# A change to a kernel

A Trainium2 kernel in Tile for eight cores. Each change is traced through the code before it is run; then its result is given, and at the end why.

## The inputs

From the reference program:

~~~python
D_MODEL = 1024
BATCH = 1
SEQ = 256
DEPTH = 2
N_MIXERS = 2
SSM_EXPAND = 2
D_INNER = SSM_EXPAND * D_MODEL
HEAD_DIM = 64
N_SSM_HEADS = D_INNER // HEAD_DIM
N_GROUPS = 4
HEADS_PER_GROUP = N_SSM_HEADS // N_GROUPS
D_STATE = 128
SSM_CONV = 4
CONV_DIM = D_INNER + 2 * N_GROUPS * D_STATE
IN_PROJ_DIM = 2 * D_INNER + 2 * N_GROUPS * D_STATE + N_SSM_HEADS
CHUNK = 128
CF_KERNEL = 31
N_MEM = 256
XA_HEADS = 4
XA_HEAD_DIM = D_MODEL // XA_HEADS
D_FF = 2816
FFN_CONV = 3
EPS = 1e-6
kernel_name = "hybrid_ssd_conformer_memxattn_convffn"
_first_inputs = setup_float32
_narrow_inputs = setup_float32
~~~

The reference program's inputs, by name, type and shape, before any split over the cores:

~~~text
x: bfloat16 [1, 256, 1024]
mem: bfloat16 [1, 256, 1024]
norm_g: bfloat16 [2, 6, 1024]
ssm_in_w: bfloat16 [1, 1024, 5152]
ssm_conv_w: bfloat16 [1, 4, 3072]
ssm_conv_b: bfloat16 [1, 3072]
ssm_dt_bias: bfloat16 [1, 32]
ssm_A_log: bfloat16 [1, 32]
ssm_D: bfloat16 [1, 32]
ssm_norm_g: bfloat16 [1, 2048]
ssm_out_w: bfloat16 [1, 2048, 1024]
cf_pw1_w: bfloat16 [1, 1024, 2048]
cf_pw1_b: bfloat16 [1, 2048]
cf_dw_w: bfloat16 [1, 31, 1024]
cf_dw_b: bfloat16 [1, 1024]
cf_ln_g: bfloat16 [1, 1024]
cf_ln_b: bfloat16 [1, 1024]
cf_pw2_w: bfloat16 [1, 1024, 1024]
cf_pw2_b: bfloat16 [1, 1024]
xa_mem_g: bfloat16 [2, 1024]
xa_q_w: bfloat16 [2, 1024, 1024]
xa_kv_w: bfloat16 [2, 1024, 2048]
xa_o_w: bfloat16 [2, 1024, 1024]
ffn_in_w: bfloat16 [2, 1024, 5632]
ffn_conv_w: bfloat16 [2, 3, 5632]
ffn_conv_b: bfloat16 [2, 5632]
ffn_out_w: bfloat16 [2, 2816, 1024]
~~~

## The kernel

This version passes the check below. Parts that the changes do not touch are left out, as marked.

~~~python
from concourse import mybir
import concourse.bass as bass
AF = mybir.ActivationFunctionType
ALU = mybir.AluOpType
AX = mybir.AxisListType
BF = mybir.dt.bfloat16
F32 = mybir.dt.float32
I32 = mybir.dt.int32
ALL8 = ("core_a", "core_b", "hbm")
D = 1024
EPS = 1e-6
T = 128
KT = 8
LOOK = 0.2
PRIO = {'fp0': 2, 'sx10': 0.3, 'piece': 0.1, 'xprep0': 1.5, 'wk': 0.45, 'fold0': 1.5, 'fold1': 2, 'cfp': 0.3, 'sx11': 0.6, 'fp1': 0.45, 'PT1': 0.25, 'p51': 0.3, 'PT3': 1, 'kT0': 0.2, 'wqT': 0.25, 'p21': 0, 'memr1': 0.25, 'z0': 0.1, 'p50': 0.2, 'norms': -0.05, 'p10': 0.2, 'sx00': 0.3, 'p60': 0.3, 'p11': 0.45, 'v1': 0.6, 'xback1': 1, 'wqf': 0.15, 'WK0': 0.3, 'E01': 0.4, 'sx01': 1, 'xup': 0.1, 'R2': 0.1, 'p61': 0, 'v0': 0.45, 'kT1': 2, 'E00': 0, 'mem1': 2, 'foldc': 0.2, 'xT0': 0.05, 'xprep1': 2, 'mem0': 2, 'xback0': 1.5, 'memr0': 0.6, 'p30': 0, 'ssmc': 0.3, 'mscale': 0.6, 'xT1': 1, 'p41': 0.15, 'E11': 0, 'p20': 0.05, 'p40': 0.2, 'p00': 0.1, 'p01': 0.2, 'z1': 2, 'decay': 0.1}
class Chain:
    def __init__(self, gen, ready, prio, name):
        self.gen, self.ready, self.prio, self.name = gen, ready, prio, name
        self.prev = ready
        self.req = None
        self.at = None
class Order:
    LAT = {"P": 0.2, "D": 0.1, "A": 0.15, "G": 0.1, "S": 0.0}
    def __init__(self, bank, banks, exchange, load, t0):
        self.bank, self.exchange, self.load = bank, exchange, load
        self.free = [0.0] * banks
        self.eng = dict.fromkeys("PDAGS", t0)
        self.dma = t0
        self.events = {}
        self.chains = []
        self.cur = None
        self.t0 = t0
        self.cols = {}
        self.past = []
    def idle(self, want):
        t = self.eng["P"] + 0.03
        n, i = 0, len(self.past)
        while i and n < want:
            i -= 1
            n += self.past[i][1]
        return t if n < want else max(t, self.past[i][0] + 3.413)
    def pe(self, start, cost):
        tick = int(start / 3.413)
        return cost if self.cols.get(tick - 1, 0) >= 3060 else cost * 1.55
    def spawn(self, gen, prio=0, name=""):
        prio = PRIO.get(name, prio)
        t = self.cur.ready if self.cur else self.t0
        c = Chain(gen, t, prio, name)
        old, self.cur = self.cur, c
        c.req = next(gen, None)
        self.cur = old
        if c.req is not None:
            self.chains.append(c)
    def fire(self, key, at=None):
        self.events[key] = self.cur.ready if at is None else at
    def release(self, n=1):
        for _ in range(n):
            self.free.append(self.cur.ready)
    def _step(self, c, value):
        self.cur = c
        try:
            c.req = c.gen.send(value)
        except StopIteration:
            self.chains.remove(c)
        self.cur = None
    def _settle(self):
        moved = True
        while moved:
            moved = False
            for c in sorted(self.chains, key=lambda c: (c.prio, c.ready)):
# ... lines 71 to 78 left out
                elif r[0] == "acq":
                    if len(self.free) > (0 if c.prio < 0.5 else 2):
                        self.free.sort()
                        c.ready = max(c.ready, self.free.pop(0))
                        c.prev = c.ready
                        c.at = None
                        self._step(c, self.bank())
                        moved = True
    def run(self):
        while True:
# ... lines 89 to 92 left out
            for c in self.chains:
# ... lines 94 to 96 left out
                if r[0] == "warm":
                    cand.append((self.idle(r[1]), 9, "P", r[2], c))
                elif r[0] == "ag":
                    cand.append((max(c.ready, self.eng["G"]), c.prio, "G", 0.06, c))
                elif r[0] == "load":
                    cand.append((max(c.ready, self.eng["S"], self.dma - r[2]), c.prio, "S", 0.37, c))
                else:
                    costs = r[1] if isinstance(r[1], tuple) else (r[1],) * len(r[0])
                    base = c.prev if len(r) > 2 else c.ready
                    if len(r) == 2 and c.at and c.at[0] == r[0]:
                        base = max(c.at[1], base - self.LAT[r[0]] + 0.02)
                    if r[0] == "P":
                        costs = (self.pe(max(base, self.eng["P"]), costs[0]),)
                    best = min((max(base, self.eng[e]) + k, max(base, self.eng[e]), e, k)
                               for e, k in zip(r[0], costs))
                    cand.append((best[1], c.prio, best[2], best[3], c))
            if not cand:
                raise RuntimeError("stuck: " + str([(c.name, c.req) for c in self.chains]))
            cand.sort(key=lambda x: (x[0], x[1]))
            pick = None
            for x in cand:
                if 0 < x[1] and any(m[2] == x[2] and m[1] < x[1] and m[0] < x[0] + min(x[3] - 0.1, LOOK) for m in cand):
                    continue
                pick = x
                break
            start, prio, e, cost, c = pick or cand[0]
            r = c.req
            fin = start + cost
            self.eng[e] = fin
            c.prev = c.prev if len(r) > 2 and r[0] not in ("ag", "load") else c.ready
            c.ready = max(c.ready, fin + self.LAT[e]) if len(r) > 2 else fin + self.LAT[e]
            c.at = (e, fin)
            if e == "P":
                tick = int(fin / 3.413)
                n = 1860 * r[1] if r[0] == "P" else 512
                self.cols[tick] = self.cols.get(tick, 0) + n
                self.past.append((fin, n))
            if r[0] == "ag":
                self.dma = max(self.dma, fin + 0.3) + r[2] * 0.0057
                self.events["ag", r[1]] = self.dma + 0.8
                self.exchange(r[1])
                self._step(c, None)
            elif r[0] == "load":
                self.dma = max(self.dma, fin) + r[1]
                self.events["ld", r[3]] = self.dma + (1.2 if r[2] > 1 else 2.5)
                self._step(c, None)
            elif r[0] == "warm":
                self._step(c, None)
            else:
                self._step(c, e)
def input_shard_spec():
    return {
        "ssm_out_w": (None, None, ALL8),
        "cf_pw2_w": (None, None, ALL8),
        "xa_o_w": (None, None, ALL8),
        "ffn_out_w": (None, None, ALL8),
        "cf_pw2_b": (None, ALL8),
        "cf_ln_g": (None, ALL8),
        "cf_ln_b": (None, ALL8),
        "cf_dw_b": (None, ALL8),
# ... lines 157 to 162 left out
def kernel(tc, ins, outs):
    nc = tc.nc
    last = {}
    class Eng:
        def __init__(self, e, key):
            self._e, self._k = e, key
        def __getattr__(self, name):
            f = getattr(self._e, name)
            def call(*a, **k):
                r = f(*a, **k)
                last[self._k] = r
                return r
            return call
    V, S, P, PE = (Eng(e, k) for e, k in
                   ((nc.vector, "D"), (nc.scalar, "A"), (nc.gpsimd, "G"), (nc.tensor, "P")))
    out = outs[0]
    pid_sp = nc.sync.partition_id()
    pid_pe = nc.tensor.partition_id()
    half_off = (pid_pe % 2) * 128
    with tc.sbuf_pool(name="w", bufs=1) as W, tc.sbuf_pool(name="k", bufs=2) as K, \
            tc.psum_pool(name="ps", bufs=1) as PS:
        early = tc.sbuf_pool(name="early", bufs=1)
        EA = early.__enter__()
        late = []
        def wt(shape, name, dt=BF):
            return W.tile(shape, dt, name=name)
        def ea(shape, name, dt=BF):
            return EA.tile(shape, dt, name=name)
        def la(shape, name, dt=BF):
            return late[0].tile(shape, dt, name=name)
        def psum():
            return PS.tile([128, 512], F32, name="bank", tag="bank", bufs=8)
        def tmp(shape, name, dt=BF, bufs=1):
            return K.tile(shape, dt, name=name, tag=name, bufs=bufs)
        def mm(o, l, r, start, stop):
            PE.matmul(o, l, r, start=start, stop=stop)
        S.preload_act_table_set("natural_log_exp_and_others")
        RMn = ea([128, 128], "RMn")
        RM1 = ea([128, 128], "RM1")
# ... lines 202 to 204 left out
        dtb = wt([128, 4], "dtb")
        alog = wt([128, 4], "alog")
        dsk = wt([128, 4], "dsk")
        Wx = ea([128, KT, 4, 128], "Wx")
        Wz = ea([128, KT, 256], "Wz")
# ... lines 210 to 280 left out
        def bank_of(n):
            if n[0] in "mt":
                return f"{n[0]}{int(n[1]) % 3}{n[2]}"
            if n[0] == "c":
                return f"f0{n[1]}0"
            if n == "v1":
                return "yg0"
            return f"{n[0]}0{n[2:]}" if n[0] in "pf" else n
        size = {}
        for n, f in shapes.items():
            size[bank_of(n)] = max(f, size.get(bank_of(n), 0))
        evb = {n: wt([128, 8, f], "ev_" + n) for n, f in size.items()}
        ev = {n: evb[bank_of(n)][:, :, 0:f] for n, f in shapes.items()}
        pay = {n: wt([128, f], "pay_" + n) for n, f in shapes.items()}
        PTn = wt([128, 96], "PTn", F32)
        PT1 = wt([128, 40], "PT1", F32)
        PT3 = wt([128, 71], "PT3", F32)
        S0 = [wt([128, 1], f"S0_{t}", F32) for t in range(2)]
        g2c = wt([128, 6, 2], "g2c")
        xT = wt([128, KT, 256], "xT")
        xo = wt([128, 256], "xo", F32)
        hT = ea([128, KT, 256], "hT")
        negA = wt([128, 4], "negA", F32)
        dt = wt([128, 2, 4], "dt", F32)
# ... lines 305 to 317 left out
        V0 = wt([128, 2, 128], "V0")
        KT0 = wt([128, 2, 256], "KT0")
        ptl = wt([128, 4], "ptl", F32)
        ptd = wt([128, 31], "ptd", F32)
        dg_f = wt([128, 18, 128], "dg_f")
        with tc.collective(replica_groups=[list(range(8))], shared_outs=[e[:] for e in evb.values()],
                           sems=len(ev)) as cc, tc.manual_schedule():
            sem_of = {n: cc.sems[i] for i, n in enumerate(ev)}
            def gather(n):
                inc = cc.remote_dma_broadcast_einops(ev[n].bitcast(I32), pay[n][:].bitcast(I32), remote_sem=sem_of[n],
                                                     repeat="R p f -> S p R f")
                cc.wait_inc(sem_of[n], inc, acquire=[ev[n]])
            sch = Order(psum, 8, gather, None, 9.0)
            rel, fire, spawn = sch.release, sch.fire, sch.spawn
            sch.cur = Chain(None, 12.5, 0, "")
            for k in ("RMn", "dtb", "alog", "c4", "dsk"):
                fire(("ld", k))
            sch.cur = None
            def rsq(o, i):
                P.tensor_tensor(o, i, nhalf[:], ALU.pow)
            def bf(b):
                return b[:].bitcast(BF)
            ssm_in = ins["ssm_in_w"][0].rearrange("(k p) f -> p k f", p=128)
            grp = (pid_sp // 2) * 128
            cw = ins["ssm_conv_w"][0]
            cb = ins["ssm_conv_b"]
            pw1 = ins["cf_pw1_w"][0].rearrange("(k p) f -> p k f", p=128)
            def dma(o, i):
                r = nc.sync.dma_start(out=o, in_=i)
                if paced[0]:
                    tc.add_manual_dep(r.ins, last["D"].ins.name, mybir.DependencyInfo(
                        mybir.DependencyClass.Sync, mybir.DependencyReason.DATA), reason="pace")
            paced = [False]
            def L(key, cost, o, i, ahead=0.1):
                yield "load", cost, ahead, key
                dma(o, i)
            def LK(key, cost, o, i, ahead=0.1, parts=4):
                n = 8 // parts
                for q in range(parts):
                    ks = slice(q * n, q * n + n)
                    yield "load", cost / parts, ahead, (key if q == parts - 1 else (key, q))
                    dma(o[:, ks], i[:, ks])
            def kv(l):
                return ins["xa_kv_w"][l].rearrange("(k p) f -> p k f", p=128)
            def load_ffn_in(l):
                fi = ins["ffn_in_w"][l].rearrange("(k p) f -> p k f", p=128)
                for h, w in enumerate((Wg, Wu)):
                    yield from LK((f"Wgu{h}", l), 2.2, w[:, :, 0:352], fi[:, :, bass.ds(pid_sp * 352 + 2816 * h, 352)])
            def load_ffn_out(l):
                fo = ins["ffn_out_w"][l].rearrange("(r q) f -> q r f", q=352)
                wf = Wf[:].rearrange("p (r j) f -> p r j f", j=3)
                for j in range(3):
                    n = 128 if j < 2 else 96
                    yield from LK(("Wf", l, j), 1.5, wf[0:n, :, j, :], fo[j * 128:j * 128 + n])
            def load_kv(l, ahead):
                wq = ins["xa_q_w"][l].rearrange("(k p) f -> p k f", p=128)
                n = 2 if l == 0 else 4
                yield from LK(("Wv", l), 1.5, Wv[l], kv(l)[:, :, bass.ds(pid_sp * 128 + 1024, 128)], ahead, n)
                yield from LK(("Wk", l), 1.6, Wk[l], kv(l)[:, :, bass.ds((pid_sp // 2) * 256, 256)], ahead, n)
                yield from LK(("Wq", l), 1.6, Wq[l], wq, ahead, n)
            def load_o(l):
                wo = ins["xa_o_w"][l].rearrange("(k p) f -> p k f", p=128)
                yield from LK(("Wo", l), 1.5, Wo[l], wo)
            def loads():
                for t in range(2):
                    yield from L(("x", t), 0.8, xin[:, t, :], ins["x"][0, t * T:(t + 1) * T, :], 50)
                yield from L("Wdt", 0.45, Wdt[:], ssm_in[:, :, bass.ds(pid_sp * 4 + 5120, 4)], 50)
                yield from L("Wx0", 1.55, Wx[:, :, 0:2, :].rearrange("p k j f -> p k (j f)"),
                             ssm_in[:, :, bass.ds(pid_sp * 256 + 2048, 256)], 50)
                yield from L("c0", 0.02, RM1[0:8, :], cw[:, bass.ds(pid_sp * 256, 256)].rearrange("t (j p) -> j t p", j=2), 50)
                yield from L("c1", 0.02, RM1[8:16, :], cw[:, 2048:3072].rearrange("t (j q) -> j t q", j=2)[:, :, bass.ds(grp, 128)], 50)
                ng = ins["norm_g"][:, :, :].rearrange("l (s two) d -> two (l s) d", two=2)[1]
                yield from L("c2", 0.02, RM1[16:22, :], ng[:, bass.ds(pid_sp * 128, 128)], 50)
                yield from L("c3", 0.02, RM1[22:24, :], ins["ssm_norm_g"][0, bass.ds(pid_sp * 256, 256)].rearrange("(j p) -> j p", j=2), 50)
                yield from L("Wx1", 1.5, Wx[:, :, 2, :], ssm_in[:, :, bass.ds(grp + 4096, 128)], 50)
                yield from L("Wx2", 1.5, Wx[:, :, 3, :], ssm_in[:, :, bass.ds(grp + 4608, 128)], 50)
                yield from L("cb0", 0.02, brow[0:1, 0:256], cb[:, bass.ds(pid_sp * 256, 256)], 50)
                yield from L("cb1", 0.02, brow[0:1, 256:512].rearrange("a (j q) -> a j q", j=2),
                             cb[:, 2048:3072].rearrange("a (j q) -> a j q", j=2)[:, :, bass.ds(grp, 128)], 50)
                yield from L("Wz", 1.55, Wz[:], ssm_in[:, :, bass.ds(pid_sp * 256, 256)], 50)
                for t in range(2):
                    yield from L(("mem", t), 0.8, memin[:, t, :], ins["mem"][0, t * T:(t + 1) * T, :], 50)
                yield from load_kv(0, 50)
                so = ins["ssm_out_w"][0].rearrange("(k p) f -> p k f", p=128)
                for q in range(4):
                    yield from L(("Wso", q), 0.75, Wso[:, q * 4:q * 4 + 4, :], so[:, q * 4:q * 4 + 4, :], 50)
                cwf = ins["ffn_conv_w"][:, :, :].rearrange("l t (h q) -> l h t q", h=2)
                for j in range(3):
                    n = 128 if j < 2 else 96
                    for l_ in range(2):
                        r0 = 35 + j * 12 + l_ * 6
                        yield from L(("fc", j, l_), 0.02, RM3[r0:r0 + 6, 0:n],
                                     cwf[l_][:, :, bass.ds(pid_sp * 352 + j * 128, n)], 50)
                cbf = ins["ffn_conv_b"][:, :].rearrange("l (h q) -> l h q", h=2)
                yield from L("fb", 0.02, brow[0:1, 512:2048].rearrange("a (l h q) -> a l h q", l=2, h=2)[:, :, :, 0:352],
                             cbf[:, :, bass.ds(pid_sp * 352, 352)].unsqueeze(0), 50)
                yield from L("p0", 0.04, RM3[0:31, :], ins["cf_dw_w"][0], 50)
                yield from L("p2", 0.02, RM3[33:34, :], ins["cf_ln_g"][:, :], 50)
                yield from L("p3", 0.02, RM3[34:35, :], ins["cf_ln_b"][:, :], 50)
                yield from L("p1", 0.02, RM3[31:33, :],
                             ins["cf_pw1_b"][0].rearrange("(h q) -> h q", h=2)[:, bass.ds(pid_sp * 128, 128)], 50)
                yield from L("p4", 0.02, brow[0:1, 2048:2176], ins["cf_dw_b"][:, :], 50)
                yield from L("p5", 0.02, brow[0:1, 2176:2304], ins["cf_pw2_b"][:, :], 50)
                paced[0] = True
                yield from load_o(0)
                yield from load_ffn_in(0)
                yield from load_ffn_out(0)
                yield "wait", ("zproj", 0), ("zproj", 1), ("xo", -1, 0), ("xo", -1, 1), ("x", -1, 0)
                Wa, Wt, Wp2 = Wcf
                p2w = ins["cf_pw2_w"][0].rearrange("(k p) f -> p k f", p=128)
                yield from LK("Wa", 1.5, Wa, pw1[:, :, bass.ds(pid_sp * 128, 128)])
                yield from LK("Wt", 1.5, Wt, pw1[:, :, bass.ds(pid_sp * 128 + 1024, 128)])
                yield from load_kv(1, 0.1)
                yield from load_o(1)
                yield from LK("Wp2", 1.5, Wp2, p2w)
                yield from L("g5", 0.1, g5r[:], ins["norm_g"][1, 5:6, bass.ds(pid_sp * 128, 128)].to_broadcast([128, 128]))
                yield "wait", ("ffin", 0, 0), ("ffin", 0, 1)
                yield from load_ffn_in(1)
                yield "wait", ("ffout", 0, 0), ("ffout", 0, 1)
                yield from load_ffn_out(1)
            def warm():
                b = yield "acq",
                while True:
                    yield "warm", 3800, 0.13
                    mm(b[:, 0:256], ones[:], filler[:], True, True)
            def cols(key, RM, PT, n, deps):
                yield ("wait", *[("ld", d) for d in deps])
                b = yield "acq",
                yield "P", 0.1
                PE.transpose(bf(b)[:, 0:n], RM[0:n, :], ident[0:n, 0:n])
                yield "D", 0.15
                V.tensor_copy(PT[:], bf(b)[:, 0:n])
                rel()
                fire(key)
            def gcol(l, s, k):
                c = (l * 6 + s) * 8 + k
                return PTn[:, c:c + 1]
            def scale_on(e, o, i, col):
                if e == "A":
                    S.activation(o, i, AF.Copy, scale=col)
                else:
                    V.tensor_scalar(o, i, col, None, ALU.mult)
            def diag_chain(key, dst, colf, n, engs="GA"):
                for i in range(n):
                    e = yield engs, tuple({"A": 0.3, "D": 0.16, "G": 0.27}[q] for q in engs)
                    if e == "G":
                        P.affine_select(out=dst()[:, i, :], in_=colf(i).to_broadcast([128, 128]),
                                        compare_op=ALU.is_equal, fill=0.0, base=0, pattern=[[-1, 128]],
                                        channel_multiplier=1)
                    else:
                        scale_on(e, dst()[:, i, :], ident[:], colf(i))
                fire(key)
            def row(t, name, col):
                b = yield "acq",
                yield "P", 0.25
                mm(b[:, 0:128], col.to_broadcast([128, 128]), identf[:], True, True)
                yield "A", 0.2
                r = tmp([128, 128], f"{name}_{t}")
                S.copy(r[:], b[:, 0:128])
                rel()
                return r
            R2 = [None, None]
            rs0 = [None, None]
            def x_prep(t):
                ts = slice(t * T, (t + 1) * T)
                yield "wait", ("ld", ("x", t))
                yield "A", 1.0
                junk = tmp([128, D], "junk")
# ... lines 486 to 491 left out
                rs0[t] = r
                R2[t] = yield from row(t, "R2", r[:])
                fire(("R2s", t))
            def x_T(t):
                ts = slice(t * T, (t + 1) * T)
                yield "wait", ("ld", ("x", t)), "PTn"
                b = yield "acq",
                yield "P", 0.8
# ... lines 500 to 502 left out
                for h in range(2):
                    ks = slice(h * 4, h * 4 + 4)
                    yield "D", 0.6
                    V.tensor_tensor(hT[:, ks, ts], pv[:, ks], PTn[:, h * 4:h * 4 + 4].unsqueeze(2).to_broadcast([128, 4, 128]), ALU.mult)
                fire(("hT", t))
                yield "A", 0.95
                S.copy(xT[:, :, ts], pv)
# ... lines 510 to 512 left out
                yield "P", 0.1
                mm(b[:, 0:128], xin[:, t, bass.ds(pid_pe * 128, 128)], ident[:], True, True)
                yield "A", 0.2
                S.copy(xo[:, ts], b[:, 0:128])
# ... lines 517 to 519 left out
            def decay():
                yield "wait", ("ld", "alog"), ("ld", "dtb"), ("ld", "Wdt"), ("hT", 0), ("hT", 1), ("R2s", 0), ("R2s", 1)
                yield "A", 0.1
                S.activation(negA[:], alog[:], AF.Exp)
                b = yield "acq",
                yield "P", 0.5
                for t in range(2):
                    for k in range(KT):
                        mm(b[:, t * 4:t * 4 + 4], hT[:, k, t * T:(t + 1) * T], Wdt[:, k, :], k == 0, k == KT - 1)
                yield "D", 0.4
                V.tensor_scalar(negA[:], negA[:], -1.0, None, ALU.mult)
                for t in range(2):
                    V.scalar_tensor_tensor(xb[:, t, :], b[:, t * 4:t * 4 + 4], rs0[t][:], dtb[:], ALU.mult, ALU.add)
                rel()
                V.scalar_tensor_tensor(ab[:], xb[:], -1.0, xb[:], ALU.mult, ALU.max)
                yield "A", 0.35
                S.activation(ab[:], ab[:], AF.Exp, scale=-1.0)
                S.activation(ab[:], ab[:], AF.Ln, bias=1.0)
                S.preload_act_table_set("exp_and_others")
                sch.eng["A"] += 1.3
                yield "D", 0.6
                V.scalar_tensor_tensor(dt[:], xb[:], 0.0, ab[:], ALU.max, ALU.add)
                V.tensor_tensor(dA[:], dt[:], negA[:].unsqueeze(1).to_broadcast([128, 2, 4]), ALU.mult)
                V.tensor_copy(dhl[:, 0, :, :], dA[:])
                V.tensor_scalar(dts[:], dt[:], 0.125, None, ALU.mult)
                fire("dts")
                b = yield "acq",
                yield "P", 0.15
                mm(b[:, 0:8], tri[:], dhl[:, 0, :, :].rearrange("p a b -> p (a b)"), True, True)
                mm(b[:, 8:12], ones[:], dhl[:, 0, 0, :], True, True)
                yield "D", 0.2
                V.tensor_scalar(ncs[:, 0:2, :], b[:, 0:8].rearrange("p (a b) -> p a b", a=2), -1.0, None, ALU.mult)
                V.tensor_tensor(ncs[:, 2, :], b[:, 8:12], ncs[:, 0, :], ALU.add)
                rel()
                for (tj, ti) in ((0, 0), (1, 1), (0, 1)):
                    spawn(decay_block(tj, ti), 0, f"E{tj}{ti}")
# ... lines 556 to 573 left out
            def ssm_consts():
                yield "wait", ("ld", "dsk")
                yield "D", 0.5
                V.tensor_scalar(dskh[:], dsk[:], 0.5, None, ALU.mult)
                for j in range(2):
                    V.tensor_tensor(dgD[:, j, :].rearrange("p (h q) -> p h q", h=2),
                                    ident[:].rearrange("p (h q) -> p h q", h=2),
                                    dskh[:, 2 * j:2 * j + 2].unsqueeze(2).to_broadcast([128, 2, 64]), ALU.mult)
                yield "wait", "PT1"
                yield "D", 0.2
                V.memset(g2c[:], 1.0 / D)
                V.scalar_tensor_tensor(g2c[:, :, 1], PT1[:, 16:22], 1.0 / D, PT1[:, 16:22], ALU.mult, ALU.mult)
                fire("g2c")
                yield from diag_chain("dg_ssm", lambda: dg_ssm, lambda i: PT1[:, i:i + 1], 16, "GD")
            def post_col(b):
                return PT1[:, 16 + b:17 + b]
            xdt, bcs, sqy = [None, None], [None, None], [None, None]
            def ssm_z(t):
                ts = slice(t * T, (t + 1) * T)
                yield "wait", ("hT", t), ("ld", "Wz"), ("R2s", t), "PT1"
                b = yield "acq",
                pz = b[:, 0:256].rearrange("p (m i) -> p m i", m=2)
                for m in range(2):
                    yield "P", 0.55
                    for k in range(KT):
                        mm(pz[:, m, :], Wz[:, k, m * 128:(m + 1) * 128], hT[:, k, ts], k == 0, k == KT - 1)
                fire(("zproj", t))
                yield "D", 0.35
                zs = tmp([128, 2, 128], f"zs{t}")
                V.tensor_tensor(zs[:], pz, R2[t][:].unsqueeze(1).to_broadcast([128, 2, 128]), ALU.mult)
                rel()
                yield "A", 0.3
                tz = tmp([128, 2, 128], f"tz{t}")
                S.activation(tz[:], zs[:], AF.Tanh, scale=0.5)
                yield "D", 0.35
                sz = tmp([128, 2, 128], f"sz{t}")
                V.scalar_tensor_tensor(sz[:], tz[:], 1.0, zs[:], ALU.add, ALU.mult)
                fire(("sz", t))
                szs[t] = sz
            szs = [None, None]
            def ssm(t):
                ts = slice(t * T, (t + 1) * T)
                yield "wait", ("hT", t), ("ld", "Wx0")
                b = yield "acq",
                pu = b[:].rearrange("p (m i) -> p m i", m=4)
                for m in range(4):
                    if m > 1:
                        yield "wait", ("ld", f"Wx{m - 1}")
                    yield "P", 0.55
                    for k in range(KT):
                        mm(pu[:, m, :], Wx[:, k, m, :], hT[:, k, ts], k == 0, k == KT - 1)
                fire(("inproj", t))
                yield "wait", ("R2s", t)
                yield "D", 0.6
                V.tensor_tensor(ubuf[:, :, 3 + t * T:3 + (t + 1) * T], pu,
                                R2[t][:].unsqueeze(1).to_broadcast([128, 4, 128]), ALU.mult)
                rel()
                fire(("u", t))
                yield "wait", "dg_ssm", ("u", 0), ("ld", "cb0"), ("ld", "cb1")
                b = yield "acq",
                pcm = b[:].rearrange("p (m i) -> p m i", m=4)
                for m in range(4):
                    yield "P", 0.35
                    mm(pcm[:, m, :], brow[:, m * 128:(m + 1) * 128], ones[:], True, False)
                    for q in range(4):
                        mm(pcm[:, m, :], dg_ssm[:, m * 4 + q, :], ubuf[:, m, t * T + q:t * T + q + T],
                           False, q == 3)
                yield "A", 0.5
                th = tmp([128, 512], f"th{t}")
                S.activation(th[:], b[:], AF.Tanh, scale=0.5)
                yield "D", 0.6
                bc = ea([128, 4, 128], f"bc{t}")
                V.scalar_tensor_tensor(bc[:].rearrange("p m i -> p (m i)"), th[:], 1.0, b[:], ALU.add, ALU.mult)
                rel()
                bcs[t] = bc
                fire(("bc", t))
                bx = yield "acq",
                yield "P", 0.15
                for j in range(2):
                    PE.transpose(bf(bx)[:, j * 128:(j + 1) * 128], bc[:, j, :], ident[:])
                yield "wait", "dts"
                yield "D", 0.35
                xd = ea([128, 4, 64], f"xd{t}")
# ... lines 657 to 664 left out
                M = []
# ... lines 666 to 699 left out
            def ssm_out(t):
                yield ("wait", ("ag", f"yg{t}"), *[("ld", ("Wso", q)) for q in range(4)])
                b = yield "acq",
                e = ev[f"yg{t}"]
                for r in range(8):
                    if r % 4 == 0:
                        yield "P", 0.55
                    for j in range(2):
                        mm(b[:, 0:128], Wso[:, r * 2 + j, :], e[:, r, j * 128:(j + 1) * 128],
                           r == 0 and j == 0, r == 7 and j == 1)
                yield from post(0, t, b, extra=sqy[t])
            def post(b, t, bank, extra=None):
# ... lines 712 to 715 left out
                A = tmp([128, 2, 128], f"A3{t}")
# ... lines 717 to 743 left out
            def reduce_stats(n, off, ns, t):
                st = tmp([128, ns], f"st{ns}{t}", F32)
                V.tensor_reduce(st[:], ev[n][:, :, off:off + 2 * ns].bitcast(F32).rearrange("p r s -> p s r"),
                                AX.X, ALU.add)
                return st
            r1s, r2s = {}, {}
            def norms(b, t):
                n = f"t{b}{t}"
                yield "wait", ("ag", n)
                yield "D", 0.1
                st = reduce_stats(n, 0, 4 if b == 0 else 3, t)
# ... lines 755 to 771 left out
            def x_update(b, t):
# ... lines 773 to 775 left out
                R1 = yield from row(t, "R1", r1s[b, t][:])
                yield "wait", ("ag", n)
                if b == 3:
                    yield "wait", ("sx", b, t)
# ... lines 780 to 793 left out
            def R2_row(b, t):
                yield "wait", ("r2", b, t)
                R2[t] = yield from row(t, "R2", r2s[b, t][:])
                fire(("R2", b, t))
            Rm = wt([128, 256], "Rm")
            mrs = [None, None]
            def mem_rms(t):
                yield "wait", ("ld", ("mem", t))
                yield "A", 1.0
                ms = tmp([128, 1], f"ms{t}", F32)
# ... lines 804 to 818 left out
            def mem_prep(t):
                yield "wait", ("ld", ("mem", t)), "PT1"
                b = yield "acq",
                yield "P", 0.55
# ... lines 823 to 836 left out
            def mem_scale():
                yield "wait", ("mt", 0), ("mt", 1)
                for k in range(KT):
                    e = yield "AD", (0.3, 0.15)
                    scale_on(e, mT[1][:, k, :], mT[1][:, k, :], PT1[:, 32 + k:33 + k])
                for t in range(2):
                    fire(("mT", 1, t))
            def v_local():
                yield "wait", ("mT", 0, 0), ("mT", 0, 1), ("ld", ("Wv", 0))
                b = yield "acq",
                for mt in range(2):
# ... lines 848 to 856 left out
            def v_prep(l):
                yield "wait", ("mT", l, 0), ("mT", l, 1), ("ld", ("Wv", l)), ("m_done", 1, 0)
                b = yield "acq",
                for k in range(KT):
# ... lines 861 to 866 left out
                yield "ag", f"v{l}", 256
                yield "wait", ("ag", f"v{l}"), ("ld", ("Wo", l))
                for hf in range(2):
                    b = yield "acq",
# ... lines 871 to 881 left out
            def k_prep(l, prio):
                for j in range(2):
                    spawn(k_T(l, j), prio, f"kT{l}")
                if l == 0:
                    spawn(fold("WK0", lambda: Wq[0], 0, 256, 0, 2, [("Wq", 0)]), prio, "wqf")
                    return
                for j in range(2):
                    spawn(wq_T(l, j), prio, "wqT")
                for k2 in range(4):
                    spawn(wk_tile(l, k2), prio, "wk")
            def wq_T(l, j):
                yield "wait", ("ld", ("Wq", l))
                b = yield "acq",
                yield "P", 0.55
                for k in range(KT):
                    PE.transpose(bf(b)[:, k * 128:(k + 1) * 128], Wq[l][:, k, j * 128:(j + 1) * 128], ident[:])
                yield "A", 0.95
                S.copy(WqT[:, j, :], bf(b))
                rel()
                fire(("WqT", l, j))
            def k_T(l, j):
                yield "wait", ("mT", l, 0), ("mT", l, 1), ("ld", ("Wk", l))
                b = yield "acq",
                for k in range(KT):
                    if k % 4 == 0:
                        yield "P", 0.55
                    mm(b[:, 0:256], Wk[l][:, k, j * 128:(j + 1) * 128], mT[l][:, k, :], k == 0, k == KT - 1)
                yield "wait", ("mr", 0), ("mr", 1)
                yield "D", 0.35
                V.scalar_tensor_tensor((KTm if l else KT0)[:, j, :], b[:, 0:256], 1.0 / 16, Rm[:], ALU.mult, ALU.mult)
                rel()
                fire(("KTm", l, j))
# ... lines 914 to 952 left out
            def scores_old(l, t):
                b = 3 * l
                ts = slice(t * T, (t + 1) * T)
                yield "wait", f"WK{l}", ("KTm", l, 0), ("KTm", l, 1), ("x", b - 1, t)
                sx = yield from scores(l, t, lambda k: xT[:, k, ts])
                s = tmp([128, 256], f"s{t}", F32)
                yield "A", 0.3
                S.copy(s[:], sx[:, 0:256])
                rel()
                Ss[t] = s
                fire(("sx", b, t))
            def attention(l, t):
# ... lines 965 to 969 left out
                if l == 0:
                    yield "wait", ("x", b, t), "WK0", ("KTm", 0, 0), ("KTm", 0, 1)
                    sm_ = yield from scores(l, t, lambda k: xT[:, k, t * T:(t + 1) * T])
                    s = sm_[:, 0:256]
                else:
                    yield "wait", ("ag", n), ("sx", b, t)
                    s = Ss[t][:]
                    sm_ = yield from scores(l, t, lambda k: ev[n][:, k, 0:128])
# ... lines 978 to 1020 left out
                yield "ag", f"p{l}{t}", 128
                yield "wait", ("ag", f"p{l}{t}"), ("vp", l), ("ld", ("Wo", l))
                o = yield "acq",
                yield "P", 0.55
# ... lines 1025 to 1027 left out
                yield from post(b + 1, t, o)
            def fold(key, w, c0, c1, l, s, deps):
                yield ("wait", "PTn", *[("ld", d) for d in deps])
                for k in range(KT):
                    n = c1 - c0
                    e = yield ("AD", (0.1 + n * 0.0011, 0.09 + n * 0.0004)) if l == 0 else ("A", 0.1 + n * 0.0011)
                    scale_on(e, w()[:, k, c0:c1], w()[:, k, c0:c1], gcol(l, s, k))
                fire(key)
            def ffn_prep(l):
                for h, w in enumerate((Wg, Wu)):
                    spawn(fold(("fold", l, h), lambda w=w: w, 0, 352, l, 4, [(f"Wgu{h}", l)]), 2, f"fold{l}")
                yield "wait", "PT3"
                if l == 1:
                    yield ("wait", *[("fbr", 0, t, j) for t in range(2) for j in range(3)])
                v = PT3[:, 35:71].rearrange("p (j l r) -> p l j r", j=3, l=2)[:, l]
                yield from diag_chain(("dg_f", l), lambda: dg_f, lambda i: v[:, i // 6, i % 6:i % 6 + 1], 18)
            def ffn(l, t):
# ... lines 1045 to 1051 left out
                for j in range(3):
                    p = yield "acq",
                    for h, w in enumerate((Wg, Wu)):
                        yield "P", 0.55
                        for k in range(KT):
                            mm(p[:, h * 128:(h + 1) * 128], w[:, k, j * 128:(j + 1) * 128], xT[:, k, ts], k == 0, k == KT - 1)
                    spawn(ffn_piece(l, t, j, p), sch.cur.prio + PRIO.get("piece", 0), f"piece{t}")
                fire(("ffin", l, t))
                if l == 1:
                    spawn(x_back(t), 1, f"xback{t}")
                o = yield "acq",
                for j in range(3):
                    yield "wait", ("ag", f"f{l}{t}{j}"), ("ld", ("Wf", l, j))
                    yield "P", 0.55
                    for r in range(8):
# ... lines 1067 to 1079 left out
                rel()
                yield "ag", f"t5{t}", 2
                yield "ag", n, 128
                yield from final(t)
            def ffn_piece(l, t, j, p):
                yield "wait", ("R2", 3 * l + 1, t)
                if l == 1:
                    yield "wait", ("fbr", 0, 1, j)
# ... lines 1088 to 1090 left out
                V.tensor_tensor(fb[:, :, cs], p[:, 0:256].rearrange("p (h i) -> p h i", h=2),
                                R2[t][:].unsqueeze(1).to_broadcast([128, 2, 128]), ALU.mult)
                rel()
                fire(("fb", l, t, j))
                yield "wait", ("fb", l, 0, j), ("dg_f", l), ("ld", "fb")
                c = yield "acq",
                yield "P", 0.6
                for h in range(2):
                    o = c[:, h * 128:(h + 1) * 128]
                    b0 = 512 + (l * 2 + h) * 384 + j * 128
                    mm(o, brow[:, b0:b0 + 128], ones[:], True, False)
                    for q in range(3):
                        mm(o, dg_f[:, j * 6 + h * 3 + q, :], fb[:, h, t * T + q:t * T + q + T], False, q == 2)
                fire(("fbr", l, t, j))
                yield "A", 0.2
                th = tmp([128, 128], f"thf{t}")
                S.activation(th[:], c[:, 0:128], AF.Tanh, scale=0.5)
                yield "D", 0.2
                sg = tmp([128, 128], f"sg{t}")
                V.scalar_tensor_tensor(sg[:], th[:], 1.0, c[:, 0:128], ALU.add, ALU.mult)
                yield "D", 0.2
                V.tensor_tensor(pay[f"f{l}{t}{j}"][:], sg[:], c[:, 128:256], ALU.mult)
                rel()
                yield "ag", f"f{l}{t}{j}", 128
            csb = [None, None]
            def cf_prep():
                yield "wait", "PT3", ("ld", "p5"), ("inproj", 0), ("inproj", 1)
                yield "D", 0.3
                V.tensor_scalar(ptl[:, 0:3], PT3[:, 32:35], 0.5, None, ALU.mult)
                V.tensor_scalar(ptd[:], PT3[:, 0:31], 0.5, None, ALU.mult)
                V.tensor_scalar(brow[0:1, 2176:2304], brow[0:1, 2176:2304], 2.0, None, ALU.mult)
                fire("ptl")
                spawn(fold(("foldc", 0), lambda: Wcf[0], 0, 128, 1, 0, ["Wa"]), 2, "foldc")
                spawn(fold(("foldc", 1), lambda: Wcf[1], 0, 128, 1, 0, ["Wt"]), 2, "foldc")
                yield from diag_chain("dg_c", lambda: dg_c, lambda i: ptd[:, i:i + 1], 31)
            def conformer(t):
                ts = slice(t * T, (t + 1) * T)
                yield "wait", ("m_done", 2, t)
                spawn(norms(2, t), sch.cur.prio + PRIO.get("norms", 0), f"norms{t}")
                spawn(x_update(2, t), sch.cur.prio + PRIO.get("xup", 0), f"xup{t}")
                spawn(R2_row(2, t), sch.cur.prio + PRIO.get("R2", 0), f"R2{t}")
                yield "wait", ("x", 2, t), ("foldc", 0), ("foldc", 1), "ptl"
                p = yield "acq",
                pa = p[:, 0:256].rearrange("p (m i) -> p m i", m=2)
                for m, w in enumerate(Wcf[:2]):
                    yield "P", 0.55
                    for k in range(KT):
                        mm(pa[:, m, :], w[:, k, :], xT[:, k, ts], k == 0, k == KT - 1)
                yield "wait", ("R2", 2, t)
                yield "D", 0.35
                u = tmp([128, 2, 128], f"ucf{t}")
                V.tensor_tensor(u[:], pa, R2[t][:].unsqueeze(1).to_broadcast([128, 2, 128]), ALU.mult)
                rel()
                yield "A", 0.25
                th = tmp([128, 128], f"thc{t}")
                S.activation(th[:], u[:, 1, :], AF.Tanh, scale=0.5, bias=ptl[:, 0:1])
                yield "D", 0.15, "par"
                a = tmp([128, 128], f"acf{t}")
                V.tensor_scalar(a[:], u[:, 0, :], PT3[:, 31:32], None, ALU.add)
                yield "D", 0.2
                V.scalar_tensor_tensor(cbuf[:, 30 + t * T:30 + (t + 1) * T], th[:], 1.0, a[:], ALU.add, ALU.mult)
                fire(("cb", t))
                yield "wait", ("cb", 0), "dg_c", ("ld", "p4")
                p = yield "acq",
                o = p[:, 0:128]
# ... lines 1156 to 1176 left out
                yield "ag", f"ls{t}", 4
                yield "wait", ("ag", f"ls{t}")
                yield "D", 0.3
                mv = reduce_stats(f"ls{t}", 0, 2, t)
# ... lines 1181 to 1206 left out
                yield "ag", f"c{t}", 128
                yield "wait", ("ag", f"c{t}"), ("ld", "Wp2"), ("ld", "p5")
                p = yield "acq",
                o = p[:, 0:128]
# ... lines 1211 to 1216 left out
            def x_back(t):
                yield "wait", ("x", 4, t)
                p = yield "acq",
                yield "P", 0.55
                for k in range(KT):
                    PE.transpose(bf(p)[:, k * 128:(k + 1) * 128], xT[:, k, t * T:(t + 1) * T], ident[:])
                yield "A", 0.95
                x = memin[:, t, :]
                S.copy(x, bf(p))
                rel()
                xf[t] = x
                fire(("xf", t))
            def final(t):
                n = f"m5{t}"
                yield "wait", ("ag", f"t5{t}")
                yield "D", 0.17
                st = reduce_stats(f"t5{t}", 0, 1, t)
# ... lines 1234 to 1236 left out
                rsq(r[:], st[:])
                yield "wait", ("ag", n), ("xf", t)
                o = hT[:].rearrange("p k f -> p (k f)")[:, t * 1024:(t + 1) * 1024].rearrange("p (k f) -> p k f", k=8)
                xv = xf[t].rearrange("p (k f) -> p k f", k=8)
# ... lines 1241 to 1247 left out
            def stream(t):
                phases = [ssm(t), ssm_out(t), attention(0, t), ffn(0, t), conformer(t), attention(1, t), ffn(1, t)]
                for i, ph in enumerate(phases):
                    if sch.cur:
                        sch.cur.prio = PRIO.get(f"p{i}{t}", 0)
                    yield from ph
# ... lines 1254 to 1281 left out
~~~

## The check

Each version is built for the chip and then run in the instruction-level simulator with its race detector on. The run must end, and the outputs must be finite and agree with the reference within bounds. A version can fail by a data race, a semaphore race, a deadlock, NaN or inf, wrong values, a read of memory that it has not written, or a refusal by the build. The simulator fills memory that was never written with NaN and refuses most reads of bytes that still belong to an earlier tile. Tile gives a tile its slot at its first write; tiles of one tag take their slots in the order in which the code first writes them, while other ready work may be reordered; a deadlock over slots is found when the kernel is built. The race detector takes semaphore waits and drains, with what follows from them, as order. Queue order serves between TensorE's matmuls and transposes, except in the row-tile case below; on another engine it does not order a compute instruction's write after an earlier compute instruction's read, whatever the distance. It also counts as data races, when nothing orders them, two engines on one PSUM bank and 32-partition quadrant, reads included; two matmuls from different row tiles of one tiling mode into one bank and quadrant; and two Pool instructions in which different Q7 cores both read or both write the same 16 partitions, the cores being counted from each operand's start partition. A wait on an engine's compute instruction covers its earlier compute instructions. Most reads of SBUF or PSUM bytes last written under another tensor's name are refused, padding included.

## Change 1, to the kernel above

~~~diff
--- before.py
+++ after.py
@@ -11,8 +11,8 @@
 EPS = 1e-6
 T = 128
 KT = 8
-LOOK = 0.2
-PRIO = {'fp0': 2, 'sx10': 0.3, 'piece': 0.1, 'xprep0': 1.5, 'wk': 0.45, 'fold0': 1.5, 'fold1': 2, 'cfp': 0.3, 'sx11': 0.6, 'fp1': 0.45, 'PT1': 0.25, 'p51': 0.3, 'PT3': 1, 'kT0': 0.2, 'wqT': 0.25, 'p21': 0, 'memr1': 0.25, 'z0': 0.1, 'p50': 0.2, 'norms': -0.05, 'p10': 0.2, 'sx00': 0.3, 'p60': 0.3, 'p11': 0.45, 'v1': 0.6, 'xback1': 1, 'wqf': 0.15, 'WK0': 0.3, 'E01': 0.4, 'sx01': 1, 'xup': 0.1, 'R2': 0.1, 'p61': 0, 'v0': 0.45, 'kT1': 2, 'E00': 0, 'mem1': 2, 'foldc': 0.2, 'xT0': 0.05, 'xprep1': 2, 'mem0': 2, 'xback0': 1.5, 'memr0': 0.6, 'p30': 0, 'ssmc': 0.3, 'mscale': 0.6, 'xT1': 1, 'p41': 0.15, 'E11': 0, 'p20': 0.05, 'p40': 0.2, 'p00': 0.1, 'p01': 0.2, 'z1': 2, 'decay': 0.1}
+LOOK = 0.4
+PRIO = {}
 class Chain:
     def __init__(self, gen, ready, prio, name):
         self.gen, self.ready, self.prio, self.name = gen, ready, prio, name
@@ -132,13 +132,13 @@
                 self.cols[tick] = self.cols.get(tick, 0) + n
                 self.past.append((fin, n))
             if r[0] == "ag":
-                self.dma = max(self.dma, fin + 0.3) + r[2] * 0.0057
-                self.events["ag", r[1]] = self.dma + 0.8
+                self.dma = max(self.dma, fin + 0.45) + r[2] * 0.0057
+                self.events["ag", r[1]] = self.dma + 0.9
                 self.exchange(r[1])
                 self._step(c, None)
             elif r[0] == "load":
-                self.dma = max(self.dma, fin) + r[1]
-                self.events["ld", r[3]] = self.dma + (1.2 if r[2] > 1 else 2.5)
+                self.dma = max(self.dma, fin + 0.4) + r[1]
+                self.events["ld", r[3]] = self.dma + (2.1 if r[2] > 1 else 3.0)
                 self._step(c, None)
             elif r[0] == "warm":
                 self._step(c, None)
@@ -330,8 +330,8 @@
             sch = Order(psum, 8, gather, None, 9.0)
             rel, fire, spawn = sch.release, sch.fire, sch.spawn
             sch.cur = Chain(None, 12.5, 0, "")
-            for k in ("RMn", "dtb", "alog", "c4", "dsk"):
-                fire(("ld", k))
+            for k, at in (("RMn", 12.8), ("dtb", 14), ("alog", 14), ("c4", 14.5), ("dsk", 18)):
+                fire(("ld", k), at=at)
             sch.cur = None
             def rsq(o, i):
                 P.tensor_tensor(o, i, nhalf[:], ALU.pow)
@@ -348,10 +348,10 @@
                     tc.add_manual_dep(r.ins, last["D"].ins.name, mybir.DependencyInfo(
                         mybir.DependencyClass.Sync, mybir.DependencyReason.DATA), reason="pace")
             paced = [False]
-            def L(key, cost, o, i, ahead=0.1):
+            def L(key, cost, o, i, ahead=0.75):
                 yield "load", cost, ahead, key
                 dma(o, i)
-            def LK(key, cost, o, i, ahead=0.1, parts=4):
+            def LK(key, cost, o, i, ahead=0.75, parts=4):
                 n = 8 // parts
                 for q in range(parts):
                     ks = slice(q * n, q * n + n)
@@ -381,11 +381,11 @@
             def loads():
                 for t in range(2):
                     yield from L(("x", t), 0.8, xin[:, t, :], ins["x"][0, t * T:(t + 1) * T, :], 50)
+                yield from L("c0", 0.02, RM1[0:8, :], cw[:, bass.ds(pid_sp * 256, 256)].rearrange("t (j p) -> j t p", j=2), 50)
+                yield from L("c1", 0.02, RM1[8:16, :], cw[:, 2048:3072].rearrange("t (j q) -> j t q", j=2)[:, :, bass.ds(grp, 128)], 50)
                 yield from L("Wdt", 0.45, Wdt[:], ssm_in[:, :, bass.ds(pid_sp * 4 + 5120, 4)], 50)
                 yield from L("Wx0", 1.55, Wx[:, :, 0:2, :].rearrange("p k j f -> p k (j f)"),
                              ssm_in[:, :, bass.ds(pid_sp * 256 + 2048, 256)], 50)
-                yield from L("c0", 0.02, RM1[0:8, :], cw[:, bass.ds(pid_sp * 256, 256)].rearrange("t (j p) -> j t p", j=2), 50)
-                yield from L("c1", 0.02, RM1[8:16, :], cw[:, 2048:3072].rearrange("t (j q) -> j t q", j=2)[:, :, bass.ds(grp, 128)], 50)
                 ng = ins["norm_g"][:, :, :].rearrange("l (s two) d -> two (l s) d", two=2)[1]
                 yield from L("c2", 0.02, RM1[16:22, :], ng[:, bass.ds(pid_sp * 128, 128)], 50)
                 yield from L("c3", 0.02, RM1[22:24, :], ins["ssm_norm_g"][0, bass.ds(pid_sp * 256, 256)].rearrange("(j p) -> j p", j=2), 50)
@@ -427,7 +427,7 @@
                 p2w = ins["cf_pw2_w"][0].rearrange("(k p) f -> p k f", p=128)
                 yield from LK("Wa", 1.5, Wa, pw1[:, :, bass.ds(pid_sp * 128, 128)])
                 yield from LK("Wt", 1.5, Wt, pw1[:, :, bass.ds(pid_sp * 128 + 1024, 128)])
-                yield from load_kv(1, 0.1)
+                yield from load_kv(1, 0.75)
                 yield from load_o(1)
                 yield from LK("Wp2", 1.5, Wp2, p2w)
                 yield from L("g5", 0.1, g5r[:], ins["norm_g"][1, 5:6, bass.ds(pid_sp * 128, 128)].to_broadcast([128, 128]))
@@ -537,6 +537,7 @@
                 S.activation(ab[:], ab[:], AF.Ln, bias=1.0)
                 S.preload_act_table_set("exp_and_others")
                 sch.eng["A"] += 1.3
+                fire("ln")
                 yield "D", 0.6
                 V.scalar_tensor_tensor(dt[:], xb[:], 0.0, ab[:], ALU.max, ALU.add)
                 V.tensor_tensor(dA[:], dt[:], negA[:].unsqueeze(1).to_broadcast([128, 2, 4]), ALU.mult)
@@ -590,7 +591,7 @@
             xdt, bcs, sqy = [None, None], [None, None], [None, None]
             def ssm_z(t):
                 ts = slice(t * T, (t + 1) * T)
-                yield "wait", ("hT", t), ("ld", "Wz"), ("R2s", t), "PT1"
+                yield "wait", ("hT", t), ("ld", "Wz"), ("R2s", t), "PT1", "ln"
                 b = yield "acq",
                 pz = b[:, 0:256].rearrange("p (m i) -> p m i", m=2)
                 for m in range(2):
@@ -638,6 +639,7 @@
                     for q in range(4):
                         mm(pcm[:, m, :], dg_ssm[:, m * 4 + q, :], ubuf[:, m, t * T + q:t * T + q + T],
                            False, q == 3)
+                yield "wait", "ln"
                 yield "A", 0.5
                 th = tmp([128, 512], f"th{t}")
                 S.activation(th[:], b[:], AF.Tanh, scale=0.5)
@@ -1103,10 +1105,10 @@
                         mm(o, dg_f[:, j * 6 + h * 3 + q, :], fb[:, h, t * T + q:t * T + q + T], False, q == 2)
                 fire(("fbr", l, t, j))
                 yield "A", 0.2
-                th = tmp([128, 128], f"thf{t}")
+                th = tmp([128, 128], f"thf{t}{j}")
                 S.activation(th[:], c[:, 0:128], AF.Tanh, scale=0.5)
                 yield "D", 0.2
-                sg = tmp([128, 128], f"sg{t}")
+                sg = tmp([128, 128], f"sg{t}{j}")
                 V.scalar_tensor_tensor(sg[:], th[:], 1.0, c[:, 0:128], ALU.add, ALU.mult)
                 yield "D", 0.2
                 V.tensor_tensor(pay[f"f{l}{t}{j}"][:], sg[:], c[:, 128:256], ALU.mult)
~~~

### Trace

1. The diff, hunk by hunk.
 - `LOOK` goes from 0.2 to 0.4 and `PRIO` becomes `{}`. This changes the emission order of all chains and the bank threshold in `acq`.
 - The `ag` and `load` time constants change, for the model only.
 - `fire(("ld", k), at=at)` sets the model's event times for five initial loads.
 - `ahead` becomes 0.75 in `L`, `LK` and `load_kv(1, ...)`.
 - The loads `c0` and `c1` (RM1 rows 0 to 15) move before `Wdt` and `Wx0`.
 - `fire("ln")` is added in `decay`, with waits on `"ln"` in `ssm_z` and `ssm`.
 - The tags `thf{t}` and `sg{t}` become `thf{t}{j}` and `sg{t}{j}`.

2. `PRIO` and lookups. `PRIO.get(name, prio)` falls back to the spawn argument, and `PRIO.get("piece", 0)`, `PRIO.get("norms", 0)` and `PRIO.get(f"p{i}{t}", 0)` fall back to 0. Is any key read as `PRIO[...]`? Every printed use has a default. Both streams now run at priority 0 in every phase, so the test `len(self.free) > (0 if c.prio < 0.5 else 2)` lets them take the last bank. Before, `p00` to `p61` lay between 0 and 0.45, also below 0.5. The streams' own admission is unchanged.

3. Banks: can the allocator starve? There are 8 banks and `warm` holds one for good. In `ffn`, a stream takes p for j=0, 1, 2, then `o`, so four at most. Two streams want 4 + 4 + 1 = 9. A piece gives p back after its DVE multiply, then takes `c` and releases that after the `pay` write. The p is held while `("R2", 3l+1, t)` and, for l=1, `("fbr", 0, 1, j)` are pending. Stream 0 at l=1 waiting on `fbr` of stream 1 at l=0 is the tight case: 3 p's, one `o` and the warm bank make 5, leaving 3 for stream 1. Stream 1 at l=0 waits for R2 of its own token block, and its row needs one bank.
 Would stream 1 take all 3 for its p's before that row? Stream 0 reaches l=1 ffn only after the conformer and `attention(1, 0)`, which lie several exchanges later in the model's clock; the same spread held before. `ffn`'s head and part of `run` are left out, so the exact interleaving is not decidable from print. The suspicion stays as a residual chance of bank starvation.

4. Low-priority chains. `x_back` is spawned at 1, so it needs more than 2 free banks. Its only dependent is `final`, through `("xf", t)`. While it waits, do others hold banks that need it? Before `("xf", t)` matters, `ffn` has executed `rel()` and issued its `ag`; no bank is held on it in the printed lines. The `fold` chains at 2 take no bank, so they are merely late. Closed.

5. The `ln` event. In `decay` the printed order is `S.activation(ab[:], ab[:], AF.Ln, bias=1.0)`, the preload of `exp_and_others`, `sch.eng["A"] += 1.3`, `fire("ln")`. `fire` stores `self.cur.ready`, and `self.cur` is set inside `_step`, so the call is legal. `ssm_z` waits before its `acq` and holds nothing. `ssm` waits with the pcm bank held: t=0 and t=1 hold one each, plus warm, so three. Does `decay` need anything from `ssm` before `ln`? Its wait lists `alog`, `dtb`, `Wdt`, `hT` and `R2s`; those come from loads, `x_T` and `x_prep`, none of which wait on an `ssm` event in print. It needs one bank, released after the `xb` writes. No cycle. The loads `alog` and `dtb` are fired at 14 in the initial loop.

6. The effect on ACT tables. `Tanh` in both functions now follows the preload in program order on ACT. The Trainium skill (ScalarE: Activation LUTs) says a function absent from the active set gives wrong results silently. The wait keeps these Tanh calls after the switch, so the new order cannot split Exp, Ln and Tanh badly at those places.

7. Moved loads. Does `c0` or `c1` arriving earlier meet another writer of RM1? They write rows 0 to 7 and 8 to 15; `c2` writes 16 to 21 and `c3` 22 to 23, disjoint. Keys are unchanged, so a `cols` chain waiting on `("ld", d)` still waits for them. All are emitted before the transpose, and Tile adds the real DMA waits; the model's times are not the synchronisation.

8. Larger `ahead`. A load is still yielded in the one `loads` chain, in sequence. Could 0.75 emit a refill before an old read? `load_ffn_in(1)` is after `"wait", ("ffin", 0, 0), ("ffin", 0, 1)`, fired after the last matmul on Wg and Wu. `load_ffn_out(1)` is after both `ffout`. `Wa` is after `zproj`, `xo` and `x`. Events gate emission whatever the time constant. For `Wo`, `Wk`, `Wq` and `Wv` the lists are indexed by l; their allocation is left out. A paced load adds an edge on the latest emitted DVE instruction, always earlier in program order, so, slot waits apart, no loop arises.

9. Tags. `tmp` uses `bufs=1`. With `thf{t}` three pieces shared one slot; now each j has its own. For j=0, l=0: th is written by ACT and read by the `sg` op; sg is then read by the `pay` multiply. The next writer of that tag is l=1, whose input follows the exchange of `f0{t}{j}`. So no slot cycle is possible inside one layer. Each tile is 128 bf16, 256 bytes: 2 kinds × 2 t × 2 extra j = 8 tiles, 2 KiB per partition. The total cannot be formed, and the growth is small.

10. Shared receive buffers under a new emission order. `bank_of` maps `c{t}` to `f0{t}0`, `v1` to `yg0` and `p1t` to `p0t`. Is a remote write possible before a peer has read? `v_prep` waits `("m_done", 1, 0)`, reached only after `ssm_out(0)` and the first attention in stream order; this core's own data there needs the `p00` gather of all cores, and a peer's `p00` needs its own read of `yg0`. `c{t}` comes after `ffn(0, t)` and `m_done` 2. `p1t` follows several all-core exchanges after `p0t`. These are explicit event waits and data dependencies, not priorities, so they survive `PRIO = {}`.

11. Shared Python state. `R2[t]` is rebound by each `R2_row`. Could `ssm_z(t)` read a later R2 when delayed? Its `sz` is stored in `szs[t]` for the gated `yg`, whose consumer lies partly in left-out lines. The next `R2_row` is that of `ffn(0, t)`, after that exchange. For `ffn_piece`, R2 changes only after the mixer's output, which sums all pieces' gathers. `dg_f` for l=1 waits for all six `fbr`. These orders are explicit.

12. Weighing. The riskiest new access is the early Tanh beside the Ln phase, closed by `yield "wait", "ln"`. Next is slot reuse among pieces, closed by the `{j}` tags. The remaining risk is a bank or slot cycle under flat priorities in lines left out; no printed line leads to one. The forecast is a pass, with a deadlock at build time as the chief alternative.

Verdict before the run: it passes the check (chance of passing: 68 in 100).

### Result

The version passed the check.

## Why change 1 passed

A near version deadlocked:

~~~text
concourse.bass_interp.DeadlockException: Deadlock detected!
Tile sg0_1338 (needed by I-1339, InstTensorScalarPtr from kernel.py::172) is waiting for a slot of tag 'sg0' (without tag= or offset=, a tile's tag is its name) of pool 'k' (bufs=1); all of that tag's slots are held by sg0_1325.
If the tiles on a line above must be live at the same time, raise bufs= for their tag or give some of them another tag.
Core 0, ins I-1340, InstTensorTensor from kernel.py::172 deadlocked waiting for instruction I-1339, InstTensorScalarPtr from kernel.py::172 to start in instruction I-1340
[cut]
~~~

From that version to this one (the hunks that bear on the fault; 8 others are left out):

~~~diff
--- before.py
+++ after.py
@@ -12,6 +12,6 @@
 T = 128
 KT = 8
-LOOK = 0.2
-PRIO = {'v1': 0.25, 'memr1': 1, 'fp1': 0, 'p11': 0.1, 'cfp': 0.2, 'ssmc': 0.45, 'xback1': 0.3, 'xback0': 2, 'p00': 0, 'sx11': 2, 'E11': 0.1, 'fp0': 1, 'memr0': 2, 'mem0': 1, 'wk': 0.4, 'R2': 0.1, 'PT3': 2, 'piece': 0.1, 'kT1': 0.3, 'sx00': 0, 'norms': -0.05, 'mscale': 0.45, 'foldc': 0.3, 'xT0': 0.1, 'sx10': 0.45, 'sx01': 0.15, 'WK0': 0.3, 'z1': 0.4, 'p60': 0.6, 'v0': 0.25, 'fold0': 1.5, 'mem1': 0.15, 'p50': 0, 'wqf': 0.25, 'xup': 0, 'E01': 0.25, 'fold1': 1.5, 'kT0': 0.1, 'E00': 0.15, 'xT1': 0.3, 'z0': 0.25, 'p41': 0.1, 'p61': 0, 'xprep0': 0, 'xprep1': 0.05, 'p21': 0.05, 'p40': 0, 'PT1': 0, 'p51': 0.1, 'wqT': 1.5}
+LOOK = 0.4
+PRIO = {}
 class Chain:
     def __init__(self, gen, ready, prio, name):
@@ -1104,8 +1106,8 @@
                 fire(("fbr", l, t, j))
                 yield "A", 0.2
-                th = tmp([128, 128], f"thf{t}")
+                th = tmp([128, 128], f"thf{t}{j}")
                 S.activation(th[:], c[:, 0:128], AF.Tanh, scale=0.5)
                 yield "D", 0.2
-                sg = tmp([128, 128], f"sg{t}")
+                sg = tmp([128, 128], f"sg{t}{j}")
                 V.scalar_tensor_tensor(sg[:], th[:], 1.0, c[:, 0:128], ALU.add, ALU.mult)
                 yield "D", 0.2
~~~

The easiest place to break is `ffn_piece`. A piece writes `sg` with `V.scalar_tensor_tensor`, then executes `yield "D", 0.2` before the `V.tensor_tensor` into `pay` that reads it. At that yield the scheduler may emit another piece's DVE step. `K.tile` is called with `bufs=1`, so under the tag `sg{t}` the three pieces of a stream share one slot.

The near version shows the result. `sg0_1338`, first written by I-1339, waits for the slot held by `sg0_1325`, while I-1340, an InstTensorTensor, waits for I-1339 to start. I-1340 is likely the multiply that reads the earlier tile: `tc.manual_schedule()` keeps it behind I-1339 on DVE, so the slot is never given back. The rule comes from the message and the check's text on slots: with `bufs=1`, a tag's slot must be released before its next tile's first write.

`sg = tmp([128, 128], f"sg{t}{j}")` gives each j its own slot. The next writer of that tag is layer 1, after the exchange of `f0{t}{j}`. `thf{t}{j}` does the same for the Tanh tile. The kernel before the change had the shared tag too; likely only the emission order from its `PRIO` kept each pair together. `PRIO = {}` removes that order, and the new tags make it unnecessary.

On a chip. No chip run of this version is shown, and a pass in the simulator leaves that open.

The trace in hindsight. The forecast was right. Step 9 decided it: the shared slot and the `{j}` tags, with 8 added tiles of 256 bytes, 2 KiB, recounted correctly. It did not say how the old tag fails: the yield between the `sg` write and the `pay` multiply on DVE. Step 12 ranked the Tanh order above the slot reuse, but the kernel before the change passed without any `"ln"` wait, and the near version failed on the slot.

The run settles step 3's bank doubt and step 12's slot or bank cycle for this emission order only. Steps 3, 5 and 8 leaned on left-out parts of `ffn`, `x_T`, `x_prep` and the weight allocations. Step 10 left the `f1` names and the `m`/`t` names of `bank_of` unexamined.

To carry over. When a change reorders generator-driven emission under `tc.manual_schedule()`, look for a yield between the write and the last read of a `bufs=1` tile on one engine, and check whether another live chain writes the same tag.
